# A change to a kernel

A Trainium2 kernel in Tile. Each change is traced through the code before it is run; then its result is given, and at the end why.

## The inputs

From the reference program:

~~~python
D_MODEL = 1024
BATCH = 1
SEQ = 256
DEPTH = 2
PLE_DIM = 256
EPS = 1e-6
CHUNK = 64
ROPE_THETA = 10000.0
RET_HEADS = 4
RET_DK = 128
RET_DV = 256
RET_QK = RET_HEADS * RET_DK
RET_V = RET_HEADS * RET_DV
GDN_HEADS = 8
GDN_DK = 128
GDN_DV = 128
GDN_QK = GDN_HEADS * GDN_DK
GDN_V = GDN_HEADS * GDN_DV
GDN_CONV_DIM = 2 * GDN_QK + GDN_V
CONV_WIDTH = 4
D_FF = 2816
N_EXPERTS = 8
TOP_K = 2
D_FF_EXPERT = 1408
N_DENSE = (DEPTH + 1) // 2
N_MOE = DEPTH // 2
OFF_RQ = RET_QK
OFF_RK = OFF_RQ + RET_QK
OFF_RV = OFF_RK + RET_V
OFF_RG = OFF_RV + RET_V
OFF_GQKV = OFF_RG + GDN_CONV_DIM
OFF_GZ = OFF_GQKV + GDN_V
OFF_GA = OFF_GZ + GDN_HEADS
OFF_GB = OFF_GA + GDN_HEADS
OFF_MG_RET = OFF_GB + D_MODEL
D_IN = OFF_MG_RET + D_MODEL
SPLIT_IDX = (OFF_RQ, OFF_RK, OFF_RV, OFF_RG, OFF_GQKV, OFF_GZ, OFF_GA, OFF_GB, OFF_MG_RET)
N_MIXERS = 2
N_A_LAYERS = (DEPTH + 1) // 2
N_B_LAYERS = DEPTH // 2
HG_EXPAND = 128
HG_HEADS = D_MODEL // HG_EXPAND
HG_KDIM = HG_EXPAND
HG_CHUNK = 32
def setup_inputs(seed=0):
    out = dict(first_inputs(seed))
    for name, value in second_inputs(seed + 1).items():
        if name != "x":
            out[name + "_2"] = value
    return out
def setup_inputs(seed=0):
    import zlib
    import numpy as np
    out = dict(_drawn_inputs(seed))
    spreads = {}
    factors = {'norm_ple': 8.0}
    for name, (base, spread) in spreads.items():
        noise = np.random.default_rng([zlib.crc32(name.encode()), seed]).standard_normal(out[name].shape)
        drawn = base * np.exp(spread * noise) if base else spread * noise
        out[name] = jnp.asarray(drawn.astype(out[name].dtype))
    for name, factor in factors.items():
        out[name] = (out[name] * factor).astype(out[name].dtype)
    return out
~~~

## The kernel

This version passes the check below. Parts that the changes do not touch are left out, as marked.

~~~python
from contextlib import ExitStack, contextmanager
import concourse.bass as bass
import concourse.tile as tile
from concourse import mybir
from concourse._compat import with_exitstack
F32 = mybir.dt.float32
F32R = mybir.dt.float32r
BF16 = mybir.dt.bfloat16
I32 = mybir.dt.int32
AF = mybir.ActivationFunctionType
OP = mybir.AluOpType
AX = mybir.AxisListType
PSUM = bass.MemoryType.PSUM
T = 256
# ... lines 15 to 20 left out
C_ID, C_M, C_D0, C_D1, C_TRI, C_NEG, C_IOTA = range(7)
NCONST = 7
# ... lines 23 to 28 left out
class Act:
    def __init__(self, kts):
        self.parts = kts
    def __getitem__(self, k):
        return self.parts[k]
ECOLS = ((0, 512), (512, 1024), (1024, DFE))
EROWS = ((0, 4), (4, 8), (8, 11))
class Net:
    def __init__(self, ctx, tc, ins):
        self.tc = tc
        self.nc = tc.nc
        self.i = ins
        self.ctx = ctx
        p = lambda name, bufs, **k: ctx.enter_context(tc.tile_pool(name=name, bufs=bufs, **k))
        self.cp = p("const", 1)
        self.wp = p("wts", 3)
        self.tp = p("tmp", 2)
        self.mm = p("mm", 4, space=PSUM)
        self.sm = p("sm", 4, space=PSUM)
        self.dg = [None, None]
        self.quiet = False
        self.late = 0
        self.fill = []
        self.nload = 0
        self.nsplit = 0
        self.every = 2
# ... lines 55 to 74 stand in the diff
                self.bg.remove(g)
    def settle(self, *gs):
        while any(g in self.bg for g in gs) if gs else self.bg:
            self.tick()
    def A(self, name, dt=F32):
        return self.ap.tile([128, 2048], dt, tag="A", name=name)
    def psm(self, name="pm"):
        return self.mm.tile([128, 512], F32, tag="mm", name=name)
    def pss(self, name="ps"):
        return self.sm.tile([128, 512], F32, tag="sm", name=name)
    def act(self, out, in_, func=AF.Copy, scale=1.0, bias=0.0, **k):
        self.nc.scalar.activation(out, in_, func, scale=scale, bias=bias, **k)
    def tt(self, out, a, b, op):
        self.nc.vector.tensor_tensor(out, a, b, op=op)
    def ts(self, out, a, s1, s2=None, op0=OP.mult, op1=None):
        if op1 is None:
            self.nc.vector.tensor_scalar(out, a, s1, None, op0=op0)
        else:
            self.nc.vector.tensor_scalar(out, a, s1, s2, op0=op0, op1=op1)
    def stt(self, out, a, s, b, op0=OP.mult, op1=OP.mult):
        self.nc.vector.scalar_tensor_tensor(out, a, s, b, op0=op0, op1=op1)
    def mmul(self, out, lhsT, rhs, start=True, stop=True, skip=False):
        self.nc.tensor.matmul(out, lhsT, rhs, start=start, stop=stop, skip_group_check=skip)
    def tr(self, out, in_):
        self.nc.tensor.transpose(out, in_, self.ident)
    def pow(self, out, in_, n, half=None):
        self.nc.gpsimd.tensor_tensor(out, in_, (half if half is not None else self.nhalf)[:, :n], op=OP.pow)
    def setup(self, p):
        nc = self.nc
        i = self.i
        self.cst = self.cp.tile([128, NCONST, 128], F32, name="cst")
        nc.sync.dma_start(self.cst[:, 0, :], i["cst"][:, 0, :])
        self.ident = self.cst[:, C_ID, :]
        self.M = self.cst[:, C_M, :]
# ... lines 109 to 113 left out
        self.u = tuple(self.cp.tile([128, 2048], F32R, name=n) for n in ("uh", "ul"))
    def columns(self, items, new):
# ... lines 116 to 119 left out
            if cur + n > 128:
                rows.append([])
                cur = 0
            rows[-1].append((name, ap, cur, n))
            cur += n
        tiles = []
        for g in rows:
            t = new()
            for name, ap, r0, n in g:
                nc.sync.dma_start(t[r0:r0 + n, :], ap)
            tiles.append(t)
        def finish():
            for g, t in zip(rows, tiles):
                tot = g[-1][2] + g[-1][3]
                ps = self.pss("pscol")
                nc.tensor.transpose(ps[:, :tot], t[:tot, :], self.ident[:tot, :tot])
                c = self.cp.tile([128, tot], F32, name="col_" + g[0][0])
                nc.vector.tensor_copy(c, ps[:, :tot])
                for name, ap, r0, n in g:
# ... lines 139 to 168 stand in the diff
                nc.gpsimd.tensor_tensor(lo[:, :m], src, hi[:, :m].bitcast(F32), op=OP.subtract)
            else:
                self.tt(lo[:, :m], src, hi[:, :m].bitcast(F32), OP.subtract)
            parts += [(hi[:, k * n:(k + 1) * n], lo[:, k * n:(k + 1) * n]) for k in range(ke - k0)]
        self.nsplit += 1
        if self.fill and not self.hold and not self.quiet and self.nsplit % self.every == 0:
            self.fill.pop(0)()
        return parts
    def w3(self, w):
        return w.rearrange("(k p) n -> p k n", p=128)
    def ws_block(self, ps, w, c0, act, k0=0, first=True, last=True, skip=False):
        n = len(w)
        for k in range(n):
            ah, al = act[k0 + k]
            wh, wl = (x[:, c0:c0 + 128] for x in w[k])
            self.mmul(ps, wh, ah, start=first and k == 0, stop=False, skip=skip)
            self.mmul(ps, wh, al, start=False, stop=False, skip=skip)
            self.mmul(ps, wl, ah, start=False, stop=last and k == n - 1, skip=skip)
    def ws(self, view, act, name="pm"):
        w = self.load(view)
        ps = self.psm(name)
# ... lines 190 to 193 left out
    def ts_tile(self, ps, w, act, t, k0=0, first=True, last=True, cut=None, then=None):
        n = len(w)
        for k in range(n):
            if k == cut and then is not None:
                then()
            ah, al = act[k0 + k]
# ... lines 200 to 204 left out
    def tok(self, view, act, name="pt"):
        return self.toks([view], act, [name])[0]
    def toks(self, views, act, names, tile=None):
        if tile is not None:
            tile(0)
        w = [self.load(v) for v in views]
        ps = [self.psm(n) for n in names]
        for t in range(2):
            for k in range(KT):
                if k == self.late and tile is not None and not t:
# ... lines 215 to 223 left out
    def as_act(self, hi, lo):
        h3 = hi.rearrange("p (k t) -> p k t", t=T)
        l3 = lo.rearrange("p (k t) -> p k t", t=T)
        return [(h3[:, k, :], l3[:, k, :]) for k in range(h3.shape[1])]
    def ssq_begin(self):
        self.ss = self.tp.tile([128, 2, 2], F32, tag="ss", name="ss", bufs=3)
    def ssq_add(self, t, c, src):
        junk = self.tp.tile([128, 512], BF16, tag="junk", name="junk", bufs=2)
        self.act(junk, src, AF.Square, scale=1.0 / 32, accum_out=self.ss[:, t, c:c + 1])
    def rms(self, t, diag=True):
        ms = self.tp.tile([128, 1], F32, tag="ms", name="ms", bufs=4)
        rs = self.tp.tile([128, 1], F32, tag="rs", name="rs", bufs=4)
# ... lines 236 to 240 left out
    def diag(self, rs):
        dg = self.tp.tile([128, 128], F32, tag="diag", name="diag", bufs=2)
        self.ts(dg, self.ident, rs)
        return dg
    def norm(self, g, shift=None):
        a = self.as_act(*self.u)
        done = []
        def tile(t):
            if t in done:
                return
            done.append(t)
            dg = self.dg[t]
            tk = slice(t * 128, (t + 1) * 128)
            for j in range(2):
                ps = self.pss("pn")
                for b in range(4):
                    k = 4 * j + b
                    self.mmul(ps[:, b * 128:(b + 1) * 128], self.h[:, t, k * 128:(k + 1) * 128], dg)
                for b in range(4):
                    k = 4 * j + b
                    p = ps[:, b * 128:(b + 1) * 128]
                    uh, ul = a[k][0][:, tk], a[k][1][:, tk]
                    gk = g[:, k:k + 1]
                    if shift is None:
                        self.act(uh, p, AF.Identity, scale=gk)
                        self.stt(ul, p, gk, uh.bitcast(F32), OP.mult, OP.subtract)
                    else:
                        x = self.tp.tile([128, 128], F32, tag="ux", name="ux", bufs=2)
                        if k % 2:
                            self.act(x, p, AF.Identity, scale=gk, bias=shift[:, k:k + 1])
                        else:
                            self.ts(x, p, gk, shift[:, k:k + 1], OP.mult, OP.add)
                        self.act(uh, p, AF.Identity, scale=gk, bias=shift[:, k:k + 1])
                        self.tt(ul, x, uh.bitcast(F32), OP.subtract)
# ... lines 275 to 281 left out
    def out_proj(self, w, a, take, tile=None, nxt=None, late=False):
        kt = w.shape[1]
        ps = [[self.psm("po") for c in range(2)] for t in range(2)]
        for k1 in range(kt % 4 or 4, kt + 1, 4):
            k0 = max(k1 - 4, 0)
            first, last = k0 == 0, k1 == kt
            view = lambda c: self.load(w[:, k0:k1, c * 512:(c + 1) * 512])
            if last:
                self.settle()
                self.quiet = True
            if last or first and tile is not None:
                ws = [view(c) for c in range(2)]
                for t in range(2):
                    if first and tile is not None:
                        tile(t)
                    for c in range(2):
                        then = None
                        if t and c and last and nxt is not None:
                            then = lambda: self.follow(nxt)
                        self.ts_tile(ps[t][c], ws[c], a, t, k0, first, last, 3 if late else 0, then)
# ... lines 302 to 304 left out
            else:
                for c in range(2):
                    x = view(c)
                    for t in range(2):
                        self.ts_tile(ps[t][c], x, a, t, k0, first, False)
                        self.tick()
        self.late = 6 if late else 4
    def follow(self, nxt):
        self.next = nxt()
        self.next[1](0)
    def split_out(self, a, k, ps, scale=None, n=2):
        hi, lo = a
        h = hi[:, k * T:(k + n) * T]
        l = lo[:, k * T:(k + n) * T]
        if scale is None:
# ... lines 320 to 324 left out
    def silu2(self, dst, ps, tag="th"):
        th = self.tp.tile([128, 512], F32, tag=tag, name="th", bufs=2)
# ... lines 327 to 329 left out
    def mixer(self, l, nxt):
# ... lines 331 to 334 left out
        u, tile = self.next
        with self.phase("mix", 2) as mp:
# ... lines 337 to 350 left out
            qkv, st, inv, ga, rets = {}, {}, {}, {}, {}
# ... lines 352 to 354 left out
            def chains():
                yield from wait(4)
                self.gdn_bias()
                for p in range(4):
# ... lines 359 to 361 left out
                    yield from self.gdn_chain(l, p, qkv[p], st)
            def inverses():
                for n in range(2):
                    while 2 * n + 1 not in st:
# ... lines 366 to 368 left out
            def begin(p):
                if p // 2 in inv and p not in begun and p in st:
                    begun[p] = self.invert_begin(st[p][0], *inv[p // 2], p % 2)
            def solve():
                for p in range(4):
# ... lines 374 to 378 left out
                    yield from self.gdn_out(l, st[p], begun[p], lambda: begin(p + 1), sgz, p, ga)
# ... lines 380 to 404 left out
            self.settle(*pre)
            gate(0)
            gate(1)
            self.settle(hg)
# ... lines 409 to 413 left out
            for n in range(8):
                j = n % 4
                if n == 4:
                    for k in (5, 6, 7):
                        gate(k)
                    self.settle()
# ... lines 420 to 433 left out
            self.out_proj(wo, ma, self.residual, nxt=nxt)
    def qk(self, name):
        return self.mp.tile([128, 2, 2, T], F32, tag="qk", name=name, bufs=2)
    def gdn_gates(self, l, u, w, rest):
        nc, mp = self.nc, self.mp
        c0 = 6144 + 768
        ps = [self.psm("pgz") for _ in range(2)]
# ... lines 441 to 444 left out
        if rest is not None:
# ... lines 446 to 454 left out
        self.ts(bt, bt, 0.5, 0.5, OP.mult, OP.add)
# ... lines 456 to 459 left out
        self.ts(s, e, 2.0, None, OP.add)
# ... lines 461 to 463 left out
        self.ts(q, y, 1.0 / 15)
# ... lines 465 to 467 left out
        self.ts(x, x, 0.0, None, OP.max)
# ... lines 469 to 473 left out
    def gdn_bias(self):
# ... lines 475 to 478 left out
        self.mmul(pc[:, 16:24], self.cst[:, C_D0, :], g[:, 0, :], start=True, stop=False)
        self.mmul(pc[:, 16:24], self.cst[:, C_D1, :], g[:, 1, :], start=False, stop=True)
        b = mp.tile([128, 3, 8], F32, name="gbias", tag="gbias")
        self.ts(b[:, 0:3:2, :], pc[:, :16].rearrange("p (t h) -> p t h", t=2), -1.0)
# ... lines 483 to 502 left out
    def gdn_chain(self, l, p, qkv, st):
# ... lines 504 to 518 left out
        self.ts(ms.rearrange("p a b c -> p (a b c)"), pn[:, :8], 4 * EPS, None, OP.add)
# ... lines 520 to 526 left out
        self.ts(fq, r[:, :, 0, :], 128.0 ** -0.5)
# ... lines 528 to 544 left out
        for t in range(2):
            for h in range(2):
                self.tr(pv[:, (t * 2 + h) * 128:(t * 2 + h + 1) * 128], vs[:, h, t * 128:(t + 1) * 128])
# ... lines 548 to 569 left out
        st[p] = U, Q, vt, fq
    def gdn_out(self, l, st, begun, then, sgz, p, ga):
        mp = self.mp
        U, Q, vt, fq = st
# ... lines 574 to 580 left out
        then()
# ... lines 582 to 692 left out
    def ret_head(self, l, hh, rets, out):
# ... lines 694 to 707 left out
        st = mp.tile([128, 2, 6], F32, tag="rst", name="rst", bufs=2)
# ... lines 709 to 711 left out
        for t in range(2):
            nc.vector.bn_stats(st[:, t, :], po[:, t * 256:(t + 1) * 256])
            nc.vector.bn_aggr(mv[:, t, :], st[:, t, :])
        ve = mp.tile([128, 2], F32, tag="rve", name="rve", bufs=2)
        self.ts(ve, mv[:, :, 1], EPS, None, OP.add)
        self.pow(rr, ve, 2)
        self.ts(nm, mv[:, :, 0], -1.0)
# ... lines 719 to 725 left out
        for b in range(2):
            for t in range(2):
                self.tr(pt[:, b * T + t * 128:b * T + (t + 1) * 128], sg[:, t, b * 128:(b + 1) * 128])
# ... lines 729 to 731 left out
    def hidden(self, u, wg, wu, fp, tile):
        hi = fp.tile([128, 22 * T], F32R, tag="fh", name="fh")
        lo = fp.tile([128, 22 * T], F32R, tag="fl", name="fl")
        for j in range(11):
            c = slice(256 * j, 256 * (j + 1))
            if j or tile is None:
                pg = self.ws(wg[:, :, c], u, "pg1")
                if j == 1 and tile is not None:
                    self.turn(fp, m, hi, lo)
# ... lines 741 to 746 left out
            if j or tile is None:
                self.split_out((hi, lo), 2 * j, m)
        return self.as_act(hi, lo)
    def turn(self, fp, m, hi, lo):
        m3 = m.rearrange("p (t d) -> p t d", t=2)
        ps = self.pss("pft")
        for b in range(2):
            for t in range(2):
                self.tr(ps[:, b * T + t * 128:b * T + (t + 1) * 128], m3[:, t, b * 128:(b + 1) * 128])
        self.split_out((hi, lo), 0, ps)
    def ffn(self, l, nxt):
        i = self.i
        u, tile = self.next
        with self.phase("ffn", 0) as fp:
            hid = self.hidden(u, self.w3(i["ffn_w_gate"][0]), self.w3(i["ffn_w_up"][0]), fp, tile)
            self.ssq_begin()
            self.rs = [None, None]
            self.out_proj(self.w3(i["ffn_w_down"][0]), hid, self.residual, nxt=nxt)
    def ple_load(self, l, pool):
        i = self.i
        pt = pool.tile([128, 2, 256], F32, tag="plx", name="plep", bufs=1)
        self.nc.sync.dma_start(pt, i["p"][l][0].rearrange("(t p) d -> p t d", p=128))
        ps = self.pss("pple")
        for b in range(2):
            for t in range(2):
                self.tr(ps[:, b * T + t * 128:b * T + (t + 1) * 128], pt[:, t, b * 128:(b + 1) * 128])
        hl = pool.tile([128, 1024], F32R, tag="plw", name="plw", bufs=1)
        hi, lo = hl[:, :512], hl[:, 512:]
        self.split_out((hi, lo), 0, ps)
        return self.as_act(hi, lo)
    def ple_part(self, l, pool, a, then):
        w = self.load(self.w3(self.i["w_ple"][l]))
# ... lines 779 to 791 stand in the diff
        u, tile = self.next
        out = {}
        def take(t, c, ps):
            if not out:
                self.ssq_begin()
                out["rs"] = [None, None]
            self.rs = out["rs"]
            th = self.tp.tile([128, 512], F32, tag="th", name="th", bufs=2)
            self.act(th, ps, AF.Tanh, scale=0.5)
            self.stt(th, th, 1.0, ple[:, t, c * 512:(c + 1) * 512], OP.add, OP.mult)
            self.residual(t, c, th, final is None)
            if c and final is not None:
                self.renorm(t, final)
        self.out_proj(self.w3(self.i["w_ple_gate"][l]), u, take, tile, nxt, late=final is not None)
    def moe_norm(self, l):
        nc, i = self.nc, self.i
        self.gm = g = self.col["norm_ffn"][:, l * 8:(l + 1) * 8]
        rt = self.cp.tile([128, 8, 8], F32, name="rt")
        nc.sync.dma_start(rt, i["router"][0].rearrange("(k p) e -> p k e", p=128))
        self.uth, self.utl = (x.rearrange("p (t d) -> p t d", t=2) for x in self.u)
        self.lg = self.tp.tile([128, 2, 8], F32, name="lg", tag="lg", bufs=1)
        def tile(t):
            rs, dg = self.rs[t], self.dg[t]
            uf = []
            for j in range(2):
                ps = self.pss("put")
                x = self.tp.tile([128, 512], F32, tag="th", name="uf", bufs=2)
                for b in range(4):
                    k = 4 * j + b
                    uf.append(x[:, b * 128:(b + 1) * 128])
                    self.mmul(ps[:, b * 128:(b + 1) * 128], self.h[:, t, k * 128:(k + 1) * 128], dg)
                for b in range(4):
                    k = 4 * j + b
                    self.act(uf[k], ps[:, b * 128:(b + 1) * 128], AF.Identity, scale=g[:, k:k + 1])
            self.act(self.uth[:, t, :], self.h[:, t, :], AF.Identity, scale=rs)
            self.stt(self.utl[:, t, :], self.h[:, t, :], rs, self.uth[:, t, :].bitcast(F32), OP.mult, OP.subtract)
            def logits():
                pl = self.pss("plog")
                for k in range(KT):
                    self.mmul(pl[:, :8], uf[k], rt[:, k, :], start=k == 0, stop=k == KT - 1)
                nc.vector.tensor_copy(self.lg[:, t, :], pl[:, :8])
                yield
            self.bg.append(logits())
# ... lines 835 to 856 stand in the diff
        for e in range(8):
            wg, wu, wd = (self.w3(self.i[n][0][e]) for n in ("exp_w_gate", "exp_w_up", "exp_w_down"))
            for c0, c1 in ECOLS:
                views += [w[:, k0:k0 + 4, c0:c1] for w in (wg, wu) for k0 in (0, 4)]
# ... lines 861 to 866 stand in the diff
        lg = self.lg
        sel, gate, rank, m, e = (small(n, 2, 8) for n in ("sel", "gate", "rank", "mx", "ex"))
        cmp, eq = small("cmp", 8, 8), small("eq", 8, 8)
        z = small("zz", 2)
        low = self.low8.rearrange("p (a b) -> p a b", b=8)
        for t in range(2):
            f = lg[:, t, None, :].to_broadcast([128, 8, 8])
            x = lg[:, t, :, None].to_broadcast([128, 8, 8])
            self.tt(cmp, f, x, OP.is_gt)
            self.tt(eq, f, x, OP.is_equal)
            self.tt(eq, eq, low, OP.mult)
            self.tt(cmp, cmp, eq, OP.add)
            nc.vector.tensor_reduce(rank[:, t, :], cmp, axis=AX.X, op=OP.add)
            nc.vector.tensor_reduce(m[:, t, 0:1], lg[:, t, :], axis=AX.X, op=OP.max)
            self.ts(m[:, t, 1:2], m[:, t, 0:1], -1.0)
            self.act(e[:, t, :], lg[:, t, :], AF.Exp, bias=m[:, t, 1:2])
        self.ts(sel, rank, 2.0, None, OP.is_lt)
        self.tt(e, e, sel, OP.mult)
        nc.vector.tensor_reduce(z, e, axis=AX.X, op=OP.add)
        nc.vector.reciprocal(z, z)
        for t in range(2):
            self.ts(gate[:, t, :], e[:, t, :], z[:, t:t + 1])
        self.gs = ep.tile([128, 2, 8, 2], F32R, name="gs", tag="gs")
        self.act(self.gs[:, :, :, 0], gate)
        self.tt(self.gs[:, :, :, 1], gate, self.gs[:, :, :, 0].bitcast(F32), OP.subtract)
        pp = self.pss("ppos")
        tri = self.cst[:, C_TRI, :]
        self.mmul(pp[:, 0:8], tri, sel[:, 0, :])
        self.mmul(pp[:, 8:16], self.ones, sel[:, 0, :], start=True, stop=False)
        self.mmul(pp[:, 8:16], tri, sel[:, 1, :], start=False, stop=True)
        self.mmul(pp[:, 16:24], self.ones, sel[:, 0, :], start=True, stop=False)
        self.mmul(pp[:, 16:24], self.ones, sel[:, 1, :], start=False, stop=True)
        pos = small("pos", 3, 8)
        nc.vector.tensor_copy(pos.rearrange("p a b -> p (a b)"), pp[:, :24])
        cm = small("cm", 1)
        nc.vector.tensor_reduce(cm, pos[:, 2, :], axis=AX.X, op=OP.max)
        ci = ep.tile([128, 1], I32, name="ci", tag="ci")
# ... lines 904 to 933 stand in the diff
                for b in range(2):
                    k = 2 * j + b
                    n = 0
# ... lines 937 to 943 stand in the diff
                    self.split_out((xh, xl), k, ps[:, b * T:(b + 1) * T], scale=self.gm[:, k:k + 1], n=1)
            return self.as_act(xh, xl)
        def scatter(q, yh, yl, fuse):
            for t in range(2):
                for c in range(2):
                    if fuse and t and c:
                        self.follow(nxt)
                    ps = self.pss("psc")
# ... lines 952 to 958 stand in the diff
                        self.residual(t, c, ps)
                    else:
                        hp = self.h[:, t, c * 512:(c + 1) * 512]
                        self.tt(hp, ps, hp, OP.add)
        def gated(pg, pu, n):
            m = ep.tile([128, 512], F32, tag="em", name="em", bufs=2)
            self.silu2(m[:, :n], pg[:, :n])
            self.stt(m[:, :n], m[:, :n], 0.5, pu[:, :n])
            return m
        def turn(m, hh, hl, c0, c1):
            n = c1 - c0
            ps = self.pss("pht")
            for k in range(n // 128):
                self.tr(ps[:, k * 128:(k + 1) * 128], m[:, k * 128:(k + 1) * 128])
            ks = slice(c0 // 128, c1 // 128)
            a = hh[:, ks, :].rearrange("p a b -> p (a b)")
# ... lines 975 to 989 stand in the diff
                    hl = ep.tile([128, 11, 128], F32R, tag="hl", name="hl", bufs=1)
                    for c0, c1 in ECOLS:
                        n = c1 - c0
                        pg, pu = self.psm("peg"), self.psm("peu")
                        for ps in (pg, pu):
                            for k0 in (0, 4):
                                w = weight()
                                self.ts_tile(ps[:, :n], w, xa, ee, k0, first=k0 == 0, last=k0 == 4)
                                if after is not None:
                                    after()
                                    after = None
                        m = gated(pg, pu, n)
                        after = lambda m=m, hh=hh, hl=hl, c0=c0, c1=c1: turn(m, hh, hl, c0, c1)
                    ha = [(hh[:, k, :], hl[:, k, :]) for k in range(11)]
                    for c in range(2):
                        ps = self.psm("pey")
                        for k0, k1 in EROWS:
                            w = weight()
                            self.ts_tile(ps, w, ha, 0, k0, first=k0 == 0, last=k1 == 11)
# ... lines 1009 to 1021 stand in the diff
        nc, i = self.nc, self.i
        self.mod = [self.cp.tile([128, 48], F32, name=f"mod{l}") for l in range(2)]
        dp = self.ctx.enter_context(self.tc.tile_pool(name="rows", bufs=1, space=bass.MemoryType.DRAM))
        self.mod_st = st = {}
        self.grow = [[dp.tile([1, D], F32, name=f"grow{l}{n}") for n in range(2)] for l in range(2)]
        def step(l, s, q):
            self.mod_end()
            raw = self.load(i["ada_w"][l][256 * q:256 * (q + 1), 1024 * s:1024 * (s + 1)].rearrange(
                "(k p) n -> p k n", p=128), split=False)
            if q == 0:
                st["acc"] = self.tp.tile([128, 1024], F32, tag="acc", name="acc", bufs=1)
            acc = st["acc"]
            for b in range(2):
                k = 2 * q + b
                if k == 0:
                    self.ts(acc, raw[:, b, :], self.cond[:, k:k + 1])
                else:
                    self.stt(acc, raw[:, b, :], self.cond[:, k:k + 1], acc, OP.mult, OP.add)
            if q == 3:
                st["end"] = lambda: finish(l, s, acc)
        def finish(l, s, acc):
            if s in (2, 5):
                for c in range(2):
                    cs = slice(c * 512, (c + 1) * 512)
                    b, n = (self.tp.tile([1, 512], F32, tag="th", name="grw", bufs=2) for _ in range(2))
# ... lines 1047 to 1060 left out
    def mod_end(self):
        f = self.mod_st.pop("end", None)
        if f is not None:
            f()
    def filled(self, n):
        while len(self.fill) > n:
            self.fill.pop(0)()
# ... lines 1068 to 1088 left out
    def out_norm(self, w, a, G, nxt=None, done=None):
        y = self.A("y").rearrange("p (t d) -> p t d", t=2)
        ssy, ssh = (self.tp.tile([128, 2, 2], F32, tag="ss", name="ss", bufs=3) for _ in range(2))
        self.rs = [None, None]
        def take(t, c, ps):
# ... lines 1094 to 1101 left out
            for n in range(2):
# ... lines 1103 to 1105 left out
                if done is not None:
# ... lines 1107 to 1109 left out
            if done is None:
                self.rs[t] = self.rms(t)
        self.out_proj(w, a, take, None, nxt, late=True)
    def ffn2(self, l, nxt=None, done=None):
        i = self.i
        w = self.w3(i["ffn_w_in"][l])
        u, tile = self.next
        with self.phase("ffn2", 1) as fp:
# ... lines 1118 to 1121 left out
            self.out_norm(self.w3(i["ffn_w_out"][l]), hid, G, nxt, done)
    def hgrn(self, nxt):
# ... lines 1124 to 1127 left out
        u, tile = self.next
        self.hold = True
        with self.phase("hgrn", 6) as hp:
# ... lines 1131 to 1143 left out
            for p in range(4):
# ... lines 1145 to 1148 left out
                self.ts(s, e, 1.0, None, OP.add)
                nc.vector.reciprocal(s, s)
                self.tt(kk[:, 2 * p:2 * p + 2, :].rearrange("p a b -> p (a b)"), e, s, OP.mult)
                for b in range(2):
                    k = 2 * p + b
                    self.ts(lf[:, k, :], s[:, b * T:(b + 1) * T], ilb[:, k:k + 1], lb[:, k:k + 1], OP.mult, OP.add)
# ... lines 1155 to 1167 left out
            ep = bt
            self.act(f2, rl, AF.Exp, scale=-1.0)
            self.act(ep, rl, AF.Exp)
# ... lines 1171 to 1178 left out
            for p in range(4):
# ... lines 1180 to 1183 left out
                if p > 1:
                    self.settle(ch[p - 2])
# ... lines 1186 to 1188 left out
                self.stt(q2, q2, 0.5, v3(ep)[:, 2 * p:2 * p + 2, :].rearrange("p a b -> p (a b)"))
# ... lines 1190 to 1196 left out
            self.out_norm(self.w3(i["hgrn_w_out"][0]), a, G, nxt)
# ... lines 1198 to 1203 left out
    def hgrn_pair(self, p, q, v, sg, kk, E, am, hp, out):
# ... lines 1205 to 1210 left out
        for t in range(2):
            for h in range(2):
                self.tr(pk[:, (2 * t + h) * 128:(2 * t + h + 1) * 128], kk[:, H + h, t * 128:(t + 1) * 128])
        kt = hp.tile([128, 2, 2, 128], F32, tag="hkt", name="hkt", bufs=2)
        self.act(kt.rearrange("p t h d -> p (t h d)"), pk)
# ... lines 1216 to 1230 left out
        for n in range(3):
# ... lines 1232 to 1235 left out
            for h in range(2):
                self.mmul(pkv[:, h * 128:(h + 1) * 128], kt[o:o + 64, t, h, :], v[o:o + 64, t, h, :])
            s = hp.tile([128, 2, 128], F32, tag=f"hS{n}", name=f"hS{n}", bufs=2)
            if n:
                self.tt(s, pkv[:, :256].rearrange("p (a b) -> p a b", b=128), S[n], OP.add)
                for h in range(2):
                    self.ts(s[:, h, :], s[:, h, :], E[:, H + h, n:n + 1])
            else:
                for h in range(2):
                    self.ts(s[:, h, :], pkv[:, h * 128:(h + 1) * 128], E[:, H + h, n:n + 1])
# ... lines 1246 to 1261 left out
    def head_out(self, po, fq, sg, pool, out, p, gains):
        ss = pool.tile([128, 2, 2], F32, tag="hss", name="hss", bufs=2)
        junk = self.tp.tile([128, 512], BF16, tag="junk", name="hjunk", bufs=2)[:, :128]
        for t in range(2):
            for h in range(2):
                n = t * 2 + h
                self.act(junk, po[:, n * 128:(n + 1) * 128], AF.Square, scale=1.0 if fq is None else fq[:, t, h:h + 1],
                         accum_out=ss[:, t, h:h + 1])
        F = pool.tile([128, 2, 2], F32, tag="hF", name="hF", bufs=2)
        self.ts(ss, ss, 1.0 / 128, EPS, OP.mult, OP.add)
        self.pow(F.rearrange("p a b -> p (a b)"), ss.rearrange("p a b -> p (a b)"), 4)
        if fq is not None:
# ... lines 1274 to 1281 left out
        for h in range(2):
            for t in range(2):
                self.tr(pt[:, h * T + t * 128:h * T + (t + 1) * 128], sg[:, t, h, :])
# ... lines 1285 to 1289 left out
    def rope_tables(self):
        nc, i = self.nc, self.i
        pos = i["positions"]
        for _ in range(16):
            yield
        with self.tc.tile_pool(name="rope", bufs=1, reuse_waits="tile") as rp:
            t = lambda n, dt=F32: rp.tile([64, T], dt, tag=n, name=n)
            pi, ang, k, r = t("rpi", I32), t("rang"), t("rk"), t("rr")
            nc.sync.dma_start(pi, bass.AP(tensor=pos.tensor, offset=pos.offset, ap=[[0, 64], [1, T]]))
            nc.vector.tensor_copy(ang, pi)
            inv, sgn = self.rc[0:64, 0:1], self.rc[0:64, 1:2]
            self.ts(ang, ang, inv)
            big = 12582912.0
            self.ts(k, ang, 0.15915494309189535, big, OP.mult, OP.add)
            self.ts(k, k, -big, None, OP.add)
# ... lines 1305 to 1307 left out
            self.ts(r, r, 3.1415925, -3.1415925, OP.min, OP.max)
# ... lines 1309 to 1311 left out
            self.ts(self.rope_s, self.rope_s, sgn)
            self.act(k, r, AF.Abs)
            self.ts(k, k, -1.0, 1.5707963267948966, OP.mult, OP.add)
            self.act(self.rope_c, k, AF.Sin)
    def attention(self, nxt):
# ... lines 1317 to 1320 left out
        u, tile = self.next
        with self.phase("att", 3) as tp:
            G = self.bcast_row(tp, "G", self.grow[1][0])
            out = self.pair("ao")
            mask = tp.tile([128, 3, 384], F32, name="amask")
# ... lines 1326 to 1329 left out
            for p in range(4):
                qk, vs = [], []
                def values():
                    for g in range(3):
                        pv = first[g] if not p and g < 2 else self.tok(vview(g, p), u, "pav")
                        v = tp.tile([128, 2, 256], F32, tag=f"v{g}", name=f"v{g}", bufs=2)
# ... lines 1336 to 1339 left out
                for g in range(3):
                    x = tp.tile([128, 2, 2, T], F32, tag=f"qk{g}", name=f"qk{g}", bufs=2)
                    st = tp.tile([64, 2, T], F32, tag="st", name="st", bufs=1)
                    for n in range(2):
# ... lines 1344 to 1346 left out
                        self.act(st[32 * n:32 * n + 32].rearrange("p a b -> p (a b)"), ps[0:32, :])
                    sw = tp.tile([64, 2, T], F32, tag="sw", name="sw", bufs=1)
                    nc.vector.stream_shuffle(sw.rearrange("p a b -> p (a b)"), st.rearrange("p a b -> p (a b)"), swap)
                    cb = self.rope_c[:, None, :].to_broadcast([64, 2, T])
                    sb = self.rope_s[:, None, :].to_broadcast([64, 2, T])
                    self.tt(st, st, cb, OP.mult)
                    self.tt(sw, sw, sb, OP.mult)
                    for n in range(2):
                        self.tt(x[0:32, n], st[32 * n:32 * n + 32], sw[32 * n:32 * n + 32], OP.add)
                    qk.append(x)
                if att is not None:
                    self.settle(att)
                att = self.att_pair(p, qk, vs, mask, tp, out)
# ... lines 1360 to 1363 left out
            self.out_norm(self.w3(i["attn_w_out"][0]), a, G, nxt)
    def att_pair(self, p, qk, vs, mask, tp, out):
# ... lines 1366 to 1369 left out
        for h in range(2):
            s = tp.tile([128, 3, 384], F32, tag="s", name="s", bufs=2)
# ... lines 1372 to 1378 left out
            m = tp.tile([128, 2], F32, tag="am", name="am", bufs=2)
            z = tp.tile([128, 2], F32, tag="az", name="az", bufs=2)
            dg = tp.tile([128, 2, 128], F32, tag="adg", name="adg", bufs=2)
            for t, (c0, c1) in enumerate(((0, 128), (128, 384))):
                nc.vector.tensor_reduce(m[:, t:t + 1], s[:, :, c0:c1], axis=AX.XY, op=OP.max)
            self.ts(m, m, -scale)
# ... lines 1385 to 1388 left out
            for t in range(2):
                self.ts(dg[:, t, :], self.ident, z[:, t:t + 1])
            sz.append((s, dg))
        for h in range(2):
            s, dg = sz[h]
            pT = tp.tile([128, 3, 384], F32, tag="pT", name="pT", bufs=1)
# ... lines 1395 to 1411 left out
def consts():
# ... lines 1413 to 1422 left out
    c[:, C_IOTA] = i
# ... lines 1424 to 1458 left out
    return {"cst": c, "cst1": c1, "cst2": c2, "cst3": c3, "cst4": c4.reshape(128, 256), "hmask": hm}
def begin(net):
# ... lines 1461 to 1468 left out
    cols = net.columns([(n, r2(i[n])) for n in ("norm_mix", "norm_ffn", "norm_ple", "ret_gn")],
                       lambda: net.tp.tile([128, 512], F32, tag="th", name="colrow", bufs=2)[:, :128])
# ... lines 1471 to 1476 left out
    def loads():
        nc.sync.dma_start(net.cst[:, 1:, :], i["cst"][:, 1:, :])
# ... lines 1479 to 1481 left out
        nc.vector.tensor_copy(net.negb, net.cst[:, C_NEG, :])
# ... lines 1483 to 1496 left out
    def rest(cols):
        for a in net.nea:
            net.act(a, a, AF.Exp)
            net.ts(a, a, -1.0)
# ... lines 1501 to 1503 left out
        net.ts(net.ret_g, col["ret_gn"], 0.5)
        net.gdn_g = cp.tile([128, 2], F32, name="gdn_g")
        net.ts(net.gdn_g, col["gdn_gn"], 0.5)
        net.hg_g = cp.tile([128, 8], F32, name="hg_g")
        net.ts(net.hg_g, col["hgrn_norm_g"], 0.5)
# ... lines 1509 to 1514 left out
        net.ts(net.cond, net.cond, 0.5, 0.5, OP.mult, OP.add)
# ... lines 1516 to 1524 left out
        net.ts(ilb, lb, -1.0, 1.0, OP.mult, OP.add)
        net.lb, net.ilb = lb, ilb
    net.deferred = loads
def network(net, out):
    net.ctx.enter_context(net.tc.manual_schedule(engines={mybir.EngineType.PE}))
# ... lines 1530 to 1538 left out
    net.next = gains("norm_mix", 0)
    for l in range(2):
        net.mixer(l, (lambda: net.moe_norm(l)) if l else lambda: gains("norm_ffn", l))
        with net.tc.tile_pool(name="ple", bufs=1, reuse_waits="tile") as pool:
            if l:
                ple = net.ple_part(l, pool, net.ple_load(l, pool), lambda: net.next[1](1))
                net.moe(l, lambda: gains("norm_ple", l))
            else:
                pa = net.ple_load(l, pool)
                net.ffn(l, lambda: gains("norm_ple", l))
                ple = net.ple_part(l, pool, pa, lambda: net.next[1](1))
# ... lines 1550 to 1587 left out
~~~

## The check

Each version is built for the chip and then run in the instruction-level simulator with its race detector on. The run must end, and the outputs must be finite and agree with the reference within bounds. A version can fail by a data race, a semaphore race, a deadlock, NaN or inf, wrong values, a read of memory that it has not written, or a refusal by the build. The simulator fills memory that was never written with NaN and refuses most reads of bytes that still belong to an earlier tile. Tile gives a tile its slot at its first write; tiles of one tag take their slots in the order in which the code first writes them, while other ready work may be reordered; a deadlock over slots is found when the kernel is built. The race detector takes semaphore waits and drains, with what follows from them, as order. Queue order serves between TensorE's matmuls and transposes, except in the row-tile case below; on another engine it does not order a compute instruction's write after an earlier compute instruction's read, whatever the distance. It also counts as data races, when nothing orders them, two engines on one PSUM bank and 32-partition quadrant, reads included; two matmuls from different row tiles of one tiling mode into one bank and quadrant; and two Pool instructions in which different Q7 cores both read or both write the same 16 partitions, the cores being counted from each operand's start partition. A wait on an engine's compute instruction covers its earlier compute instructions. Most reads of SBUF or PSUM bytes last written under another tensor's name are refused, padding included.

## Change 1, to the kernel above

~~~diff
--- before.py
+++ after.py
@@ -55,20 +55,25 @@
         self.bg = []
         self.pool_lo = False
         self.hold = False
-        self.nx = 0
-        self.slots = []
+        self.raws = [(self.wp, "raw", 3)] * 3
+        self.splits = [(self.wp, 4)] * 2
+        self.apart = False
     @contextmanager
-    def phase(self, name, n, extra=0):
+    def phase(self, name, n):
         tp = self.tc.tile_pool
         with ExitStack() as st:
-            if extra:
-                self.wx = st.enter_context(tp(name=name + "_w", bufs=extra, reuse_waits="tile"))
-            self.nx = extra
             self.php = pool = st.enter_context(tp(name=name, bufs=1, reuse_waits="tile"))
             if n:
                 self.ap = st.enter_context(tp(name=name + "_a", bufs=n, reuse_waits="tile"))
             yield pool
-            self.nx = 0
+    @contextmanager
+    def more_weights(self, nraw, nsplit):
+        with self.tc.tile_pool(name="wx", bufs=1, reuse_waits="tile") as wx:
+            self.raws = self.raws + [(wx, "raw", nraw - 1)] * (nraw - 1) + [(wx, "rawo", 1)]
+            self.splits = self.splits + [(wx, 2 * nsplit)] * nsplit
+            self.nload = self.nsplit = 0
+            yield
+            self.raws, self.splits = self.raws[:3], self.splits[:2]
     def tick(self):
         for g in list(self.bg):
             if next(g, self) is self:
@@ -139,30 +144,28 @@
                     self.col[name] = c[:, r0:r0 + n]
         return finish
     def load(self, view, split=True, eng=None):
-        x = self.fetch(view)
-        return self.parts(*x) if split else x[1]
+        r3 = self.fetch(view)
+        return self.parts(r3) if split else r3
     def fetch(self, view):
         _, kt, n = view.shape
-        if self.slots:
-            slot = self.slots.pop(0)
-        else:
-            slot = self.nload % (2 + self.nx)
+        pool, tag, nb = self.raws[-1 if self.apart else self.nload % len(self.raws)]
+        if not self.apart:
             self.nload += 1
-        pool, nb = (self.wp, 2) if slot < 2 else (self.wx, self.nx)
-        raw = pool.tile([128, 2048], F32, tag="raw", name="raw", bufs=nb + (pool is self.wp))
+        raw = pool.tile([128, 2048], F32, tag=tag, name="raw", bufs=nb)
         r3 = raw[:, :kt * n].rearrange("p (k n) -> p k n", n=n)
         self.nc.sync.dma_start(r3, view)
-        return raw, r3, pool, nb
-    def parts(self, raw, r3, pool, nb):
+        return r3
+    def parts(self, r3):
         nc = self.nc
         _, kt, n = r3.shape
-        r = raw[:, :kt * n]
+        r = r3.rearrange("p k n -> p (k n)")
+        pool, nb = self.splits[self.nsplit % len(self.splits)]
         parts = []
         k1 = (kt + 1) // 2
         for k0, ke in ((0, k1), (k1, kt)):
             src = r[:, k0 * n:ke * n]
-            hi = pool.tile([128, 1024], F32R, tag="whi", name="whi", bufs=2 * nb)
-            lo = pool.tile([128, 1024], F32R, tag="wlo", name="wlo", bufs=2 * nb)
+            hi = pool.tile([128, 1024], F32R, tag="whi", name="whi", bufs=nb)
+            lo = pool.tile([128, 1024], F32R, tag="wlo", name="wlo", bufs=nb)
             m = (ke - k0) * n
             self.act(hi[:, :m], src)
             if self.pool_lo and k0:
@@ -779,13 +782,15 @@
         ple = pool.tile([128, 2, D], F32, name="ple")
         for t in range(2):
             for c in range(2):
+                if l and t and not c:
+                    self.settle()
                 ps = self.psm("pple2")
                 cs = slice(c * 512, (c + 1) * 512)
                 self.ts_tile(ps, [(wh[:, cs], wl[:, cs]) for wh, wl in w], a, t)
                 self.act(ple[:, t, cs], ps, scale=0.5)
-            if not t:
-                self.settle()
-                then()
+                if not t and c == (not l):
+                    self.settle()
+                    then()
         self.settle()
         return ple
     def ple_gate(self, l, ple, nxt, final=None):
@@ -835,22 +840,23 @@
         return None, tile
     def moe(self, l, nxt):
         nc, tc, i = self.nc, self.tc, self.i
-        with self.phase("moe", 4, extra=1) as ep:
+        with self.more_weights(4, 0), self.phase("moe", 4) as ep:
             self.ep = ep
             self.hold = True
             views = self.expert_weights()
-            self.slots = [0] * 5
-            ahead = [self.fetch(v) for v in views[:5]]
+            ahead = [self.fetch(v) for v in views[:len(self.raws) - 1]]
             cnt = self.route()
-            ahead[:2] = [self.parts(*x) for x in ahead[:2]]
+            P = self.chosen(0, self.pos)
             n = nc.values_load(cnt, min_val=0, max_val=T)
             with tc.If(n > 128):
-                self.slots = [2] * len(views)
-                self.experts(128, [self.fetch(views[0])], views)
-            self.slots = [2, 2]
+                self.apart = True
+                pos = ep.tile([128, 3, 8], F32, tag="pos2", name="pos2")
+                self.ts(pos, self.pos, -128.0, None, OP.add)
+                self.experts(self.chosen(0, pos), pos, [], views)
+                self.apart = False
             self.ssq_begin()
             self.rs = [None, None]
-            self.experts(0, ahead, views, nxt)
+            self.experts(P, self.pos, ahead, views, nxt)
             self.hold = False
     def expert_weights(self):
         views = []
@@ -861,6 +867,14 @@
             for c in range(2):
                 views += [wd[:, k0:k1, c * 512:(c + 1) * 512] for k0, k1 in EROWS]
         return views
+    def chosen(self, q, pos):
+        P = self.ep.tile([128, 2, 2, 128], F32R, tag="P", name="P", bufs=2)
+        for ee in range(2):
+            e = 2 * q + ee
+            for t in range(2):
+                self.ts(P[:, t, ee, :], self.cst[:, C_IOTA, :], pos[:, t, e:e + 1], self.sel[:, t, e:e + 1],
+                        OP.is_equal, OP.mult)
+        return P
     def route(self):
         nc, ep = self.nc, self.ep
         small = lambda name, *s: ep.tile([128] + list(s), F32, tag=name, name=name)
@@ -904,30 +918,21 @@
         nc.vector.tensor_copy(ci, cm)
         self.sel, self.pos = sel, pos
         return ci[0:1, 0:1]
-    def experts(self, s0, ahead, views, nxt=None):
-        nc, tc, ep, i = self.nc, self.tc, self.ep, self.i
-        P = ep.tile([128, 2, 8, 128], F32R, tag="P", name="P")
-        PT = ep.tile([128, 8, T], F32R, tag="PT", name="PT")
-        ps0 = self.pos
-        if s0:
-            ps0 = ep.tile([128, 3, 8], F32, tag="pos2", name="pos2")
-            self.ts(ps0, self.pos, -float(s0), None, OP.add)
-        for e in range(8):
-            for t in range(2):
-                self.ts(P[:, t, e, :], self.cst[:, C_IOTA, :], ps0[:, t, e:e + 1], self.sel[:, t, e:e + 1], OP.is_equal,
-                        OP.mult)
-        for q in range(4):
+    def experts(self, P, pos, ahead, views, nxt=None):
+        nc, tc, ep = self.nc, self.tc, self.ep
+        todo = iter(views[len(ahead):])
+        PT = {}
+        def weight():
+            return self.parts(ahead.pop(0) if ahead else self.fetch(next(todo)))
+        def transposed(q, P):
+            PT[q] = x = ep.tile([128, 2, T], F32R, tag="PT", name="PT", bufs=2)
             ps = self.pss("ppt")
             for e in range(2):
                 for t in range(2):
-                    self.tr(ps[:, e * T + t * 128:e * T + (t + 1) * 128], P[:, t, 2 * q + e, :].bitcast(F32))
-            self.act(PT[:, 2 * q:2 * q + 2, :].rearrange("p a b -> p (a b)"), ps)
+                    self.tr(ps[:, e * T + t * 128:e * T + (t + 1) * 128], P[:, t, e, :].bitcast(F32))
+            self.act(x.rearrange("p a b -> p (a b)"), ps)
         eng = mybir.EngineType
-        todo = iter(views[len(ahead):])
-        def weight():
-            x = ahead.pop(0) if ahead else self.fetch(next(todo))
-            return self.parts(*x) if isinstance(x, tuple) else x
-        def gather(q):
+        def gather(q, P):
             xh, xl = self.pair("x")
             for j in range(4):
                 ps = self.pss("pgat")
@@ -937,7 +942,7 @@
                     for src in (self.uth, self.utl):
                         for t in range(2):
                             self.mmul(ps[:, b * T:(b + 1) * T], src[:, t, k * 128:(k + 1) * 128],
-                                      P[:, t, 2 * q:2 * q + 2, :].rearrange("p a b -> p (a b)"), start=n == 0, stop=n == 3)
+                                      P[:, t, :, :].rearrange("p a b -> p (a b)"), start=n == 0, stop=n == 3)
                             n += 1
                 for b in range(2):
                     k = 2 * j + b
@@ -952,7 +957,7 @@
                     n = 0
                     for y in (yh, yl):
                         for ee in range(2):
-                            self.mmul(ps, PT[:, 2 * q + ee, t * 128:(t + 1) * 128],
+                            self.mmul(ps, PT[q][:, ee, t * 128:(t + 1) * 128],
                                       y[:, ee * 1024 + c * 512:ee * 1024 + (c + 1) * 512], start=n == 0, stop=n == 3)
                             n += 1
                     if fuse:
@@ -975,15 +980,15 @@
             self.act(a, ps[:, :n])
             self.tt(hl[:, ks, :].rearrange("p a b -> p (a b)"), ps[:, :n], a.bitcast(F32), OP.subtract)
         with tc.manual_schedule(engines={eng.PE, eng.SP}):
-            xa = gather(0)
-            after = None
+            xa = gather(0, P)
+            after = lambda P=P: transposed(0, P)
             for q in range(4):
                 yh, yl = self.pair("y")
                 for ee in range(2):
                     e = 2 * q + ee
                     pgs = self.pss("pgs")
                     for t in range(2):
-                        self.mmul(pgs[:, 0:2], P[:, t, e, :], self.gs[:, t, e, :], start=t == 0, stop=t == 1)
+                        self.mmul(pgs[:, 0:2], P[:, t, ee, :], self.gs[:, t, e, :], start=t == 0, stop=t == 1)
                     gc = ep.tile([128, 1], F32, tag="gc", name="gc", bufs=2)
                     nc.vector.tensor_reduce(gc, pgs[:, 0:2], axis=AX.X, op=OP.add)
                     hh = ep.tile([128, 11, 128], F32R, tag="hh", name="hh", bufs=1)
@@ -1009,13 +1014,18 @@
                             if after is not None:
                                 after()
                                 after = None
+                            if ee and q < 3 and c == 0 and k0 == 4:
+                                Pn = self.chosen(q + 1, pos)
                             if ee and q < 3 and c == 0 and k0 == 8:
-                                xa = gather(q + 1)
+                                xa = gather(q + 1, Pn)
                         o = slice(ee * 1024 + c * 512, ee * 1024 + (c + 1) * 512)
                         self.act(yh[:, o], ps, AF.Identity, scale=gc)
                         self.stt(yl[:, o], ps, gc, yh[:, o].bitcast(F32), OP.mult, OP.subtract)
                 if q < 3:
-                    after = lambda q=q, yh=yh, yl=yl: scatter(q, yh, yl, False)
+                    P = Pn
+                    def after(q=q, yh=yh, yl=yl, P=P):
+                        scatter(q, yh, yl, False)
+                        transposed(q + 1, P)
                 else:
                     scatter(q, yh, yl, nxt is not None)
     def modulation(self):
~~~

### Trace

1. The hunks in order.
- `__init__`, `phase`, `more_weights`: `nx`, `slots` and `extra` go. The lists `raws` and `splits` and the flag `apart` come. A new pool `wx` holds tags `raw` (bufs `nraw - 1`) and `rawo` (bufs 1).
- `load`, `fetch`, `parts`: `fetch` returns only `r3`. The `whi`/`wlo` pool now follows `nsplit`.
- `ple_part`: `settle()` and `then()` move inside the `c` loop.
- `moe`: `more_weights(4, 0)`, prefetch of `len(self.raws) - 1` views left unsplit, `chosen(0, ...)` before the `If`, `apart` and `pos2` inside it.
- `chosen`: tag `P`, `[128, 2, 2, 128]`, bufs 2.
- `experts`: tag `PT`, `[128, 2, T]`, bufs 2, made per pair through an `sm` bank. Indices `2*q+ee` become `ee`. `Pn` is built at `k0 == 4`. `after` runs `scatter` and then `transposed`.

2. Lists outside `moe`. `raws` is three copies of `(wp, "raw", 3)` and `splits` two of `(wp, 4)`. The old code gave `bufs=nb + 1` = 3 and `2 * nb` = 4, so the counts agree. Inside `more_weights(4, 0)`, `raws` has 3 + 3 + 1 = 7 entries. `[(wx, 0)] * 0` is empty, so every split uses `wp` with 4 slots. The exit cuts the lists back with `[:3]` and `[:2]`. `r3.rearrange("p k n -> p (k n)")` merges a view cut from `raw[:, :kt * n]`, which is contiguous.

3. Prefetch. `nload` restarts at 0 and `views[:6]` are fetched: 0, 1, 2 into the three `wp` raw slots, 3, 4, 5 into the three `wx` raw slots. Does the branch need one of them? With `apart` set, `self.raws[-1]` is `rawo`, which none of the six uses, and `nload` stays 6. In the main call fetch 6 takes `6 % 7` = 6, `rawo`, released by the branch. Fetch 7 takes a `wp` slot freed by the split of view 0. Fetches 10 to 12 go to `wx`, 13 to `rawo` again. Of 8 × 18 = 144 views the last, 143, has `143 % 7` = 3, a `wx` slot. A raw tile is read only inside `parts`, so each release precedes the next need.

4. Splits. The removed `ahead[:2] = [self.parts(*x) ...]` held all four `wp` split slots across the `If`. Now none is held, so the branch may use them. Each `weight()` takes two `whi` and two `wlo`, read by the `ts_tile` on the next line. With one `rawo` slot the branch chain is DMA, split, release, next DMA. The split of view v needs the slots of view v−2, whose matmuls are earlier in the PE order, so no cycle forms.

5. Tag `P` across the `If`. The outer `P` is first written before the block, takes slot 0, and is read after it by `gather(0, P)`, the `pgs` matmuls and `transposed(0, P)`. The block runs as one unit, so slot 0 stays held for all of it, and one slot remains for the branch's four tiles. Call them B0 to B3. B0, from `self.chosen(0, pos)`, takes slot 1. B1 is written at q = 0, ee = 1, c = 0, `k0 == 4` and needs B0's release. Are all readers of B0 ahead of that point?
- `gather(0, P)`: the first matmuls of the call.
- `transposed(0, P)`: the initial `after`, fired after the first `ts_tile` of ee = 0.
- `pgs` with `P[:, t, ee, :]`: at the top of ee = 0 and ee = 1, the second before the `ECOLS` loop of ee = 1.
All precede `k0 == 4`, and none depends on B1. B1 is read by `gather(1, Pn)` at `k0 == 8`, by `pgs` at q = 1, and by `transposed(1, P)` in the `after` fired in q = 1, ee = 0. B2 is written in q = 1, ee = 1, later than all three. B3 behaves alike, and `q < 3` stops further tiles. One slot suffices. In the main call the outer `P` and three more tiles share two slots.

6. Is `after` lost before it fires? At q = 0 the initial lambda fires at `pg`, `k0 = 0` and is cleared before `after = lambda ...: turn(...)` is assigned. At the end of a pair, the last `turn` has fired in the down loop at c = 0, `k0 = 0`, so the `def after` overwrites `None`. Its defaults bind `P = Pn`, assigned on the line above.

7. Tag `PT`, two slots, none held across the `If`. `PT[0]` is written in q = 0. In q = 1 `scatter(0)` reads it, then `PT[1]` is written. In q = 3 `scatter(2)` runs, then `transposed(3)`, and the final `scatter(3, ...)` finds `PT[3]`. Each key exists before its read. The four transposes fill columns 0 to 511 of `ppt`, and the `act` writes all 2 × 256 of `x`. `PT[q][:, ee, ...]` holds expert `2q + ee`, matching `y[:, ee * 1024 ...]`.

8. Values and operands. `chosen` writes all four `[t, ee]` blocks with `pos[:, t, e]` and `sel[:, t, e]`, `e = 2q + ee`. `P[:, t, :, :]` is 256 contiguous columns. `pos2` is `pos − 128`, as before, written and read only inside the branch. The main call gets `self.pos`. All `ts` operands are 128-partition SBUF tiles starting at partition 0, so no quadrant mismatch arises on VectorE. `ppt` is written by PE and then read by ScalarE alone, one live `sm` bank at a time.

9. `ple_part`. For l = 0, `c == (not l)` means c = 1, the old position. For l = 1, `settle(); then()` follows t = 0, c = 0: the `logits` of t = 0 has run by then, and `tile(1)` allocates two `th` tiles. The earlier two are released by those logits matmuls, already issued. `tile(1)` queues the second `logits`, settled by `if l and t and not c`, before `route` reads `lg`. The matmuls between use `mm` banks and `whi`/`wlo` slots that stay live until t = 1, c = 1. `tile(1)` loads no weight, which rules out a slot cycle there.

10. Space per partition in `moe`. Old: `wx` had raw 8192 + `whi` 2 × 4096 + `wlo` 2 × 4096 = 24576, `P` 8192, `PT` 8192, total 40960. New: `wx` 4 × 8192 = 32768, `P` 2 × 2048, `PT` 2 × 2048, total 40960. The sum is unchanged. The definition of `pair` is left out and is not touched by the diff.

11. Weighing. No fault follows from the printed lines. The riskiest new access is the write of B1 into the single free `P` slot inside the branch, closed by `if ee and q < 3 and c == 0 and k0 == 4:`, which falls after the last read of B0. The residual risk is a build-time slot deadlock around the `If`, where `P`, `whi` and `wlo` are now shared across its edge. The forecast is a pass.

Verdict before the run: it passes the check (chance of passing: 77 in 100).

### Result

The version deadlocked.

~~~text
DeadlockException: Deadlock detected!
Tile P_11007 (needed by I-11004, BassTileConditionalBlock from kernel.py::851) is waiting for a slot of tag 'P' (without tag= or offset=, a tile's tag is its name) of pool 'moe' (bufs=2); only 1 of that tag's slots is held (by P_10985), but this control-flow block can't start until as many are free as its body uses.
If the tiles on a line above must be live at the same time, raise bufs= for their tag or give some of them another tag.
  line 1594, in kernel: with _tile.TileContext(nc) as tc:
~~~

## Trying a fix

The conditional block at line 851 waits for tag 'P' of pool 'moe'. The tag has bufs=2 and P_10985 holds one slot. P_10985 is the tile of `P = self.chosen(0, self.pos)`, written before `tc.If(n > 128)` and read after it by the main `experts` call. The body writes four tiles of that tag, one of them P_11007. The block starts only when as many slots are free as its body uses, here both, so reuse of a single free slot inside it, step 5's premise, is not available. The new line before the `If`, sharing `tag="P"`, sets this off. One repair is to keep the branch's tiles off the held tile's tag. A third slot could be counted into the body too, so `chosen` should use two single-slot tags. No other printed tag shows this slip: `rawo`, `PT`, `whi` and `wlo` hold nothing there.

~~~diff
--- before.py
+++ after.py
@@ -869,5 +869,6 @@
         return views
     def chosen(self, q, pos):
-        P = self.ep.tile([128, 2, 2, 128], F32R, tag="P", name="P", bufs=2)
+        tag = "P" if self.apart or q % 2 else "P0"
+        P = self.ep.tile([128, 2, 2, 128], F32R, tag=tag, name="P", bufs=1)
         for ee in range(2):
             e = 2 * q + ee
~~~

The tile held across the block takes `P0`; with `apart` set the branch uses only `P`, whose one slot is free. Each branch tile is written at `k0 == 4`, after the last read of its predecessor, so one slot suffices. The main call alternates the two tags. Space stays at 2 × 2048 bytes per partition. The remaining risk is another tag or a race that this deadlock hid, such as one around `rawo`; a pass is more likely. Chance of passing: 85 in 100.

The patched version passed the check.

The run confirms that separate tags for the tile held across the block and the branch's tiles clear the deadlock; the patched version was not run on a chip. The patch cures the fault for the check and gives the branch one slot. The forecast's "Each branch tile is written at `k0 == 4`" is false: the first comes from `self.chosen(0, pos)` before the call. Building the outer tile after the `If` would be another place.

## Why change 1 failed

The deciding rule comes from the message: the block waits at its entry for the slots that its whole body uses, however they could be handed on inside. The slot held across it is released only by reads after the block, which closes the cycle. The kernel before the change allocated `P` inside `experts`, so no `P` tile was live across the `If`.

On a chip. The build stops while the instructions are being ordered, so no program exists and nothing reaches a chip.

The trace in hindsight. Step 5 reached the right place and closed it wrongly, passing from a sound list of readers of B0 to B3 and a true count of one free slot to a false conclusion: "One slot suffices." The pass with `bufs=1` for the branch's tag agrees with the list. The unchecked assumption was that the block could start with one slot free, because slots inside it are handed on tile by tile. The step had itself noted that the block runs as one unit, and never asked how many slots must be free for that unit to start.

The printed code pointed to the answer: `rawo` and `apart` in this change, and `self.slots = [2] * len(views)` before it, keep the branch off raw-weight slots held across the `If`. The patched version uses `apart` for `P` in the same way. Step 11 named a slot deadlock around the `If` as residual risk, yet forecast a pass; its closing of the write of B1 rests on the same assumption as step 5.

To carry over. When a change leaves a tile live across a `tc.If`, check whether the body allocates any tile of the same tag, and compare the slots of that tag that the body uses with those left free. The block needs its slots free at entry, so lifetimes that rotate through the one remaining slot do not close the question.
